# A change to a kernel

A Trainium2 kernel in raw Bass. Each change is traced through the code before it is run; then its result is given, and at the end why.

## The inputs

From the reference program:

~~~python
D_MODEL = 2048
BATCH = 1
SEQ = 256
DEPTH = 1
GRID_W = 64
D_ATTN = D_MODEL // 2
HEAD_DIM = 128
N_ATTN_HEADS = D_ATTN // HEAD_DIM
WIN_R = 8
WIN_C = 16
D_REC = D_MODEL - D_ATTN
REC_BLOCKS = 8
REC_BLOCK_W = D_REC // REC_BLOCKS
CONV_W = 4
C_RG = 8.0
D_IN_PROJ = 3 * D_ATTN + 2 * D_REC
D_FF = -(-8 * D_MODEL // (3 * 256)) * 256
D_PLE = 256
EPS = 1e-6
NEG_INF = -1e9
GLA_HEADS = 4
GLA_DK = 64
GLA_DV = 128
GLA_GATE_RANK = 16
GLA_TAU = 16.0
GLA_CHUNK = 64
DIL_HEADS = 12
DIL_PATTERNS = ((128, 1), (512, 4), (2048, 16))
ROPE_THETA = 500000.0
ROPE_DIM = HEAD_DIM // 4
MASK_VALUE = -1e30
PEER_HEADS = 8
PEER_NKEYS = 128
PEER_NEXPERTS = PEER_NKEYS * PEER_NKEYS
PEER_QDIM = 256
PEER_TOPK = 16
PEER_TOKEN_BLOCK = 128
GLA_QK_W = GLA_HEADS * GLA_DK
GLA_V_W = GLA_HEADS * GLA_DV
DIL_W = DIL_HEADS * HEAD_DIM
MIX_W = GLA_V_W + DIL_W
IN_SPLITS = (GLA_QK_W, GLA_QK_W, GLA_V_W, GLA_GATE_RANK, GLA_GATE_RANK, GLA_V_W, DIL_W, DIL_W, DIL_W)
IN_W = sum(IN_SPLITS)
def setup_inputs(seed=0):
    out = dict(first_inputs(seed))
    for name, value in second_inputs(seed + 1).items():
        if name != "x":
            out[name + "_2"] = value
    return out
def setup_inputs(seed=0):
    import zlib
    import numpy as np
    out = dict(_drawn_inputs(seed))
    spreads = {}
    factors = {'rpb': 4.123,
     'b_rg_a': 8.0,
     'b_rg_i': 8.0,
     'g_attn_out': 3.862,
     'g_rec_out': 3.746,
     'g_mix_post': 2.938,
     'g_ffn_pre': 3.043,
     'g_ffn_post': 3.99,
     'g_ple_pre': 7.586,
     'g_ple_post': 4.067,
     'norm1_g_2': 5.567,
     'gla_up_f_2': 3.262,
     'gla_bias_f_2': 6.991,
     'gla_up_b_2': 3.577,
     'gla_bias_b_2': 7.076,
     'gla_out_g_2': 25.692,
     'q_norm_g_2': 8.0,
     'k_norm_g_2': 8.0,
     'norm2_g_2': 33.68}
    for name, (base, spread) in spreads.items():
        noise = np.random.default_rng([zlib.crc32(name.encode()), seed]).standard_normal(out[name].shape)
        drawn = base * np.exp(spread * noise) if base else spread * noise
        out[name] = jnp.asarray(drawn.astype(out[name].dtype))
    for name, factor in factors.items():
        out[name] = (out[name] * factor).astype(out[name].dtype)
    return out
~~~

## The kernel

This version passes the check below. Parts that the changes do not touch are left out, as marked.

~~~python
import numpy as np
import concourse.bass as bass
from concourse import mybir
from contextlib import ExitStack
F32 = mybir.dt.float32
F32R = mybir.dt.float32r
U32 = mybir.dt.uint32
BF16 = mybir.dt.bfloat16
ALU = mybir.AluOpType
ACT = mybir.ActivationFunctionType
AX = mybir.AxisListType
P = 128
T = 256
TT = T // P
D = 2048
KB = D // P
# ... lines 17 to 19 left out
NCH = 512
# ... lines 21 to 26 left out
NKEY = 128
NT = 192
QT = T - NT
PIECE = 1024
STAGES = [("in1", 80), ("out1", 32), ("ffn", 176), ("down", 88), ("gate", 36), ("in2", 96),
          ("out2", 32), ("query", 32), ("peer_down", 256), ("peer_up", 256)]
ROUND0, _n = {}, 0
for _name, _pieces in STAGES:
    ROUND0[_name] = _n // 4
    _n += _pieces
PIECES = _n
ROUNDS = PIECES // 4
def after(name, pieces):
    return 4 * ROUND0[name] + pieces
# ... lines 41 to 53 left out
def shape_constants():
    c = np.zeros((P, NCONS), np.float32)
    lane = np.arange(P)
    def put(name, a):
        o, w = CONS[name]
        c[:, o:o + w] = np.asarray(a, np.float32).reshape(P, w)
# ... lines 60 to 62 left out
    half = 16
    inv = np.float32(500000.0) ** (-np.arange(half, dtype=np.float32) / np.float32(half))
    ang = (np.arange(T, dtype=np.float32)[:, None] * inv[None, :]).astype(np.float32)
    put("cos", np.cos(ang).reshape(TT, P, half).transpose(1, 0, 2))
    put("sin", np.sin(ang).reshape(TT, P, half).transpose(1, 0, 2))
    put("scan", np.broadcast_to(np.arange(T) % 64 != 0, (P, T)))
# ... lines 69 to 71 left out
    col = np.arange(64)
    start = np.clip(col - 8, 0, 48)
    near = (col[None] >= start[:, None]) & (col[None] < start[:, None] + 16)
    band = np.where(near, 0.0, -1e9)[lane % 64].astype(np.float32)
    q = np.arange(T)
    gap = np.abs(q[:, None] - q[None, :])
    times = (gap <= 64).astype(np.float32) + (gap % 4 == 0) + (gap % 16 == 0)
# ... lines 79 to 85 stand in the diff
        def sem(name):
            return ctx.enter_context(nc.semaphore(name))
        base = -(-nc.sbuf_base // 32) * 32
        ctx.enter_context(nc.sbuf_tensor("whole", [P, (nc.sbuf_top - nc.sbuf_base - 32) // 4], F32))
        def place(name, shape, at, dt=F32):
            return nc.alloc_sbuf_tensor_at(name, shape, dt, offset=base + at)
        cons_sb = place("cons_sb", [P, NCONS], 0)
        cols_sb = place("cols_sb", [P, NCOLS], NCONS * 4)
        X_AT = 8032
        STATS = 320
        small = place("small", [P, STATS], X_AT - 4 * STATS)
        rbc = place("rbc", [P, T], 4608)
        dg = place("dg", [P, TT, P], 5632)
        assert (NCONS + NCOLS) * 4 <= 4608 and 5632 + 1024 <= X_AT - 4 * STATS
        i_t, j_t = (place(n, [P, T], 1024 * k) for k, n in enumerate(("i_t", "j_t")))
# ... lines 101 to 105 left out
        assert 4096 + 1536 * HOTS + 512 <= X_AT
        RING_AT = X_AT + 32768
        W_AT = RING_AT + 40960
        assert base + W_AT + 131072 <= nc.sbuf_usable_end, (base, nc.sbuf_usable_end)
        xx = place("xx", [P, KB, 2, T], X_AT, F32R)
        xh, xl = xx[:, :, 0, :], xx[:, :, 1, :]
        raw = place("raw", [P, 4, PIECE], RING_AT)
        hi = place("hi", [P, 4, PIECE], RING_AT + 16384, F32R)
        lo = place("lo", [P, 2, PIECE], RING_AT + 32768, F32R)
        hx = place("hx", [P, TT, D], W_AT)
        xn = place("xn", [P, TT, D], W_AT + 16384)
# ... lines 117 to 127 left out
        ps = ctx.enter_context(nc.psum_tensor("ps", [P, 8, 512], F32))
        loaded = [sem(f"loaded{k}") for k in range(4)]
        hi_done, unit_used, half_used = sem("hi_done"), sem("unit_used"), sem("half_used")
        lo_done = [sem(f"lo_done{k}") for k in range(4)]
        free_d, free_a = sem("free_d"), sem("free_a")
        x_hi, x_lo = sem("x_hi"), sem("x_lo")
        dch, ach = sem("dve_chain"), sem("act_chain")
# ... lines 135 to 170 left out
        out_stored = sem("out_stored")
# ... lines 172 to 181 left out
        hot_i_done = sem("hot_i_done")
        act_gated = sem("act_gated")
        gate_split = sem("gate_split")
        gated_done, hh_done, hl_done = sem("gated_done"), sem("hh_done"), sem("hl_done")
        fin_done = sem("fin_done")
# ... lines 187 to 193 stand in the diff
        def xr(n):
            return ps[:, 4 + n % 4, 0:XRW]
        t_z0 = place("t_z0", [P, 8, T], Z_AT)
        xc = place("xc", [P, 8, T], Z_AT + 8320)
# ... lines 198 to 216 left out
        sq_sum, sq_one = (place(n, [P, T], A1 + 14336 + 1024 * k)
                          for k, n in enumerate(("sq_sum", "sq_one")))
        y = place("y", [P, TT, D], W_AT + 16384)
        gbc = place("gbc", [P, D], W_AT + 32768)
# ... lines 221 to 249 left out
        GZ = Z_AT + 36864
# ... lines 251 to 262 left out
        wgd = place("wgd", [P, KB, 32], GZ + 28672)
        wgd_h = place("wgd_h", [P, KB, 32], GZ + 28672 + 2048, F32R)
        wgd_l = place("wgd_l", [P, KB, 32], GZ + 28672 + 4096, F32R)
        gd_t = place("gd_t", [32, T], GZ + 28672 + 6400)
        up = place("up", [32, 512], GZ + 28672 + 7424)
# ... lines 268 to 279 left out
        qry_t = place("qry_t", [P, KB, T], W2_AT)
        keys_t = place("keys_t", [P, KB, NKEY], W2_AT + 16384)
        sc_rest = place("sc_rest", [P, 32, NKEY], W2_AT + 24576)
# ... lines 283 to 287 left out
        top_u = place("top_u", [P, 32, 16], R_AT + 2048, U32)
        best = place("best", [P, 16, 16], R_AT + 6144)
        pos = place("pos", [P, 16, 16], R_AT + 7168, U32)
        pos_a = place("pos_a", [P, 16, 16], R_AT + 8192, U32)
        pos_b = place("pos_b", [P, 16, 16], R_AT + 9216, U32)
        route = place("route", [P, 3, 256], R_AT + 12288)
        top_ps = ps[:, 4, :].rearrange("p (n k) -> p n k", k=16)
        top_i = ps[:, 5, :].rearrange("p (n k) -> p n k", k=16)
        pos_f = ps[:, 6, :].rearrange("p (c n) -> p c n", c=2)
        RSUM = 296
# ... lines 298 to 310 stand in the diff
        key_f = place("key_f", [P, 2, QT], TAB_AT + 1536)
        lane = place("lane", [P, 1], TAB_AT + 2048)
        lo_x = place("lo_x", [P, 2, PIECE], X_AT, F32R)
        def lo_up(k):
# ... lines 315 to 328 stand in the diff
        def tokens_of(m):
            return slice(HOTS * m, HOTS * m + HOTS)
        def gated_before(j):
            return 0 if j < GATE0 else HOTS * min(2 * (j - GATE0) + 1, GROUPS)
        hx_end = place("hx_end", [P, TT, D], X_AT + 8192)
        class Chain:
# ... lines 335 to 346 left out
            def link(self, ins):
                self.inc(ins)
                self.wait()
            def enter(self, reg, per):
                self.reg, self.per, self.k = reg, per, 0
            def leave(self, times):
                assert self.k == self.per, (self.k, self.per)
# ... lines 354 to 373 left out
        def _(sp):
            x_in = x.rearrange("(a p) n -> p a n", a=TT)
            def x_part(c):
                f = slice(c * NCH, (c + 1) * NCH)
                sp.dma_start(hx[:, :, f], x_in[:, :, f]).then_inc(got_x[c], 16)
            def first_piece(c):
                sp.dma_start(raw[:, c, :], stream[c]).then_inc(loaded[c], 16)
            sp.dma_start(hx[:, :, 0:T], x_in[:, :, 0:T]).then_inc(got_first_x, 16)
            sp.dma_start(raw[:, 0, 0:NCH], stream[0][:, 0:NCH]).then_inc(got_first, 16)
            sp.dma_start(raw[:, 0, NCH:], stream[0][:, NCH:]).then_inc(loaded[0], 16)
            sp.dma_start(hx[:, :, T:NCH], x_in[:, :, T:NCH]).then_inc(got_x[0], 16)
            first_piece(1)
            x_part(1)
            first_piece(2)
# ... lines 388 to 406 stand in the diff
                first_of_all = first and k == 0
                pool.wait_ge(*((first_hi, 1) if first_of_all else (hi_done, i * 4 + (k + 1))))
                for half, used in enumerate((half_used, unit_used)):
                    if first_of_all and half:
                        pool.wait_ge(hi_done, 1)
                    if not (first and k < 2):
                        pool.wait_ge(used, i * 4 + (k - 1))
                    n = slice(half * NCH, (half + 1) * NCH)
                    nc.gpsimd.tensor_tensor(lo[:, k % 2, n], raw[:, k, n],
                                            hi[:, k, n].bitcast(F32), ALU.subtract)\
                        .then_inc(lo_done[k], 1)
            for k in range(4):
                take_lo(0, k, True)
            with pool.Fori(1, UP0) as i:
                for k in range(4):
                    take_lo(i, k, False)
            def up_lo(r):
                pool.wait_ge(hi_done, (UP0 + r) * 4 + 1)
                for half, used in enumerate((half_used, unit_used)):
                    pool.wait_ge(used, (UP0 + r) * 4 - (3 if r else 1))
                    n = slice(half * NCH, (half + 1) * NCH)
                    nc.gpsimd.tensor_tensor(lo_up(0)[:, n], raw[:, 0, n],
                                            hi[:, 0, n].bitcast(F32), ALU.subtract)\
                        .then_inc(lo_done[0], 1)
            def fetch_act(q):
                nc.gpsimd.indirect_dma_start(
# ... lines 433 to 457 stand in the diff
            act.dma_start(cons_sb[:, 0:P], cons[:, 0:P]).then_inc(got_ident, 16)
            act.dma_start(cols_sb[:], cols).then_inc(got_cols, 16)
            act.wait_ge(idle_set, 1)
            nc.scalar.activation(st(WARM), idle[:, 0:1], ACT.Sqrt)
            ahead = set()
            def take_hi(i, k, first=False):
                if isinstance(i, int) and (i, k) in ahead:
                    return
                act.wait_ge(loaded[k], i * 16 + 16)
                if not first:
                    act.wait_ge(unit_used, i * 4 + (k - 3))
                nc.scalar.activation(hi[:, k, :], raw[:, k, :], ACT.Copy).then_inc(hi_done, 1)
# ... lines 470 to 478 left out
            def x_squares(n, c):
# ... lines 480 to 485 left out
                for tt in range(TT):
                    if (n, c, tt) == (4, 3, 1):
                        act.wait_ge(h_new, 16)
                    f = slice(c * NCH, (c + 1) * NCH)
# ... lines 490 to 501 left out
            def norm(n, gain, following):
# ... lines 503 to 507 left out
                else:
# ... lines 509 to 513 left out
                    act.wait_ge(loaded[0], 16)
                    nc.scalar.activation(hi[:, 0, NCH:], raw[:, 0, NCH:], ACT.Copy)\
                        .then_inc(hi_done, 1)
                    act.dma_start(cons_sb[:, P:], cons[:, P:]).then_inc(got_const, 16)
# ... lines 518 to 541 left out
            act.dma_start(wg[:], w_gates).then_inc(got_wg, 16)
            act.dma_start(band_sb[:], band).then_inc(got_wg, 16)
# ... lines 544 to 575 left out
            def bias_load():
                act.wait_ge(gates_done, 4)
                act.dma_start(bias[:], rpb).then_inc(got_bias, 16)
# ... lines 579 to 658 left out
            def first_gain(c):
                f = slice(c * NCH, (c + 1) * NCH)
                act.dma_start(gbc[:, f], gains[0, :, f]).then_inc(got_first_gain[c], 16)
            first_gain(0)
            def post_squares(name):
                ends = OUT1_ENDS if name == "out1" else [22 * (c + 1) for c in range(4)]
                a0 = {"out1": 8, "down": 56}[name]
                def squares(where):
# ... lines 667 to 669 left out
                    for tt in range(TT):
                        if where == 3 and tt == 0:
                            act.wait_ge(last_tt, 1 + (name == "down"))
                        elif where == 3 or tt == 0:
                            act.wait_ge(unit_used, after(name, ends[where]))
# ... lines 675 to 721 left out
            act.dma_start(gbc[:], gains[1]).then_inc(got_gain, 16)
# ... lines 723 to 725 left out
            for c in range(4):
# ... lines 727 to 730 left out
                if c == 3:
                    act.wait_ge(unit_used, after("down", 66 + 3))
                    act.dma_start(p_sb[:], p_t).then_inc(got_ple, 16)
# ... lines 734 to 744 left out
            def sigmoids(c):
                if c < 3:
                    act.wait_ge(unit_used, after("gate", 9 * c + 9))
# ... lines 748 to 751 left out
                for tt in range(TT):
                    if c == 3:
                        act.wait_ge(*((unit_used, after("gate", 35)) if tt else (last_tt, 3)))
# ... lines 755 to 762 left out
            def second_loads():
                act.dma_start(wgd[:], w_gd).then_inc(got_in2, 16)
                act.dma_start(up[:], up_fb).then_inc(got_in2, 16)
                act.dma_start(qkg[:], qk_gain).then_inc(got_in2, 16)
                act.dma_start(qkc[:], qk_cols).then_inc(got_in2, 16)
            for c in range(4):
# ... lines 769 to 772 left out
                for u in range(9 * c + 4, 9 * c + 9):
                    take_hi(r0 + u // 4, u % 4)
                    if u == 8:
                        act.wait_ge(h_new, 8)
                        act.dma_start(gbc[:], gains[2]).then_inc(got_gain, 16)
# ... lines 778 to 809 left out
            def silu_r():
                act.wait_ge(unit_used, after("in2", 24))
# ... lines 812 to 816 left out
            def qk_squares(c):
                act.wait_ge(unit_used, after("in2", 32 + 8 * c))
# ... lines 819 to 845 left out
            def dil_load():
                act.wait_ge(g_pe, 7)
                act.dma_start(dil_sb[:], dil).then_inc(got_dil, 16)
# ... lines 849 to 904 left out
            def expert_gelu(j):
# ... lines 906 to 919 left out
                nc.scalar.activation(to, v[:, NT:T], ACT.Gelu_apprx_tanh).then_inc(free_a, 1)
# ... lines 921 to 971 left out
            act.wait_ge(unit_used, after("peer_up", 0))
            act.dma_start(hx_end[:], spill).then_inc(got_h, 16)
            act.wait_ge(act_gated, 128 - GATE0)
            for r in range(1, UPS):
                for k in range(4):
                    take_hi(UP0 + r, k)
                if r + 1 < UPS:
                    act.wait_ge(unit_used, after("peer_up", 4 * r))
                    hidden_hi(r + 1)
        @block.vector
        def _(dve):
# ... lines 983 to 985 left out
            def x_rest(n, gain, *kbs):
                for kb in kbs:
                    dve.wait_ge(x_hi, 16 * BUILD[n] + kb + 1)
                    V.scalar_tensor_tensor(out=xl[:, kb, :], in0=tr_slot(kb % 8),
                                           scalar=col(gain, kb), in1=xh[:, kb, :].bitcast(F32),
                                           op0=ALU.mult, op1=ALU.subtract).then_inc(x_lo, 1)
            def x_scale(n, rows):
# ... lines 993 to 1007 left out
                dve.wait_ge(rr_done, rows + 1)
                V.tensor_copy(rbc[:], ps[:, 4, 0:T]).then_inc(rbc_done, 1)
                dve.wait_ge(rbc_done, rows + 1)
# ... lines 1011 to 1017 left out
            def first_block(name, b):
                if b < 3:
                    dve.wait_ge(first_done, 3 * ("in1", "ffn", "in2", "query").index(name) + b + 1)
                else:
                    dve.wait_ge(unit_used, after(name, 8))
            def block_sum(b, to):
                if b < 4:
                    first_block("in1", b)
                else:
                    dve.wait_ge(unit_used, after("in1", 2 * b + 2))
# ... lines 1028 to 1096 left out
            def v_copy(c):
                dve.wait_ge(unit_used, after("in1", 40 + 8 * c))
# ... lines 1099 to 1216 left out
            def mo_lo(branch, blocks):
                src, to, kb0 = ((xc, xrec, 8), (attn_t, xx, 0))[branch]
                for n in blocks:
                    dve.wait_ge(mo_ready, 3 + n // 2 if branch else 1 + n // 4)
                    dve.wait_ge(x_hi, 16 + 8 * branch + n + 1)
                    V.scalar_tensor_tensor(out=to[:, n, 1, :], in0=src[:, n, :],
                                           scalar=col("g_mo", kb0 + n),
                                           in1=to[:, n, 0, :].bitcast(F32), op0=ALU.mult,
                                           op1=ALU.subtract).then_inc(x_lo, 1)
# ... lines 1226 to 1296 left out
            def post_chunks(name, n):
                for c in range(3):
                    dve.wait_ge(got_gain if n else got_first_gain[c], 16)
                    dve.wait_ge(free_a, {"out1": 8, "down": 56}[name] + c + 1)
# ... lines 1301 to 1348 left out
            def hidden(f, s, first=False):
                if first:
                    first_block("ffn", 2 * f)
                else:
                    dve.wait_ge(unit_used, f * 4 + after("ffn", 2))
# ... lines 1354 to 1360 left out
                else:
                    dve.wait_ge(unit_used, f * 4 + after("ffn", 4))
# ... lines 1363 to 1373 left out
                V.tensor_tensor(hid_l[:, bass.ds(f, 1), :].rearrange("p a t -> p (a t)")
# ... lines 1375 to 1377 left out
                                ALU.subtract).then_inc(free_d, 1)
# ... lines 1379 to 1387 left out
            for c in range(4):
# ... lines 1389 to 1391 left out
                for tt in range(TT):
                    dve.wait_ge(sig_done, 2 * c + tt + 1)
                    if c == 3:
                        dve.wait_ge(*((unit_used, after("gate", 36)) if tt else (emb_tt, 1)))
# ... lines 1396 to 1446 left out
            def n_copy(n, to):
                dve.wait_ge(unit_used, after("in2", 16 + 8 * n))
# ... lines 1449 to 1533 left out
            def states(d):
                dve.wait_ge(g_pe, 5 + d)
                for n in range(3):
                    c = n if d == 0 else 3 - n
                    for half in range(2):
                        at, m = inc_at(d, c, half), 2 * d + half
                        for hd in range(2):
                            rows = slice(64 * hd, 64 * hd + 64)
# ... lines 1542 to 1591 left out
            for kb in range(4):
                dve.wait_ge(x_hi, 80 + kb + 1)
                V.scalar_tensor_tensor(out=xg[:, kb, 1, :], in0=tr_slot(kb), scalar=col("g_gla", kb),
                                       in1=xg[:, kb, 0, :].bitcast(F32), op0=ALU.mult,
                                       op1=ALU.subtract).then_inc(x_lo, 1)
            k_copy(2)
            n_copy(8, lambda tt: vn[:, tt, 0:NCH])
            def head_out2(h):
                dve.wait_ge(x_hi, 80 + 4 + h + 1)
                V.tensor_tensor(xq[:, h, 1, :], ps[:, 7, 0:T], xq[:, h, 0, :].bitcast(F32),
                                ALU.subtract).then_inc(x_lo, 1)
# ... lines 1603 to 1616 left out
            for c in range(4):
                for tt in range(TT):
                    if c == 3 and tt == 0:
                        dve.wait_ge(last_tt, 4)
                    elif c == 3 or tt == 0:
                        dve.wait_ge(unit_used, after("out2", (15, 16, 24, 32)[c]))
# ... lines 1623 to 1633 left out
            V.tensor_scalar(st(MS, 2), st(SS, 2), 1.0 / D, EPS, ALU.mult, ALU.add).then_inc(ms_done, 1)
# ... lines 1635 to 1654 left out
            for b in range(KB):
                if b < 4:
                    first_block("query", b)
                else:
                    dve.wait_ge(unit_used, after("query", 2 * b + 2))
                V.tensor_reduce(qry_t[:, b, :], both_sums(b % 4), AX.X, ALU.add)\
                    .then_inc(free_d, 1)
            def early_sums(*js):
                for j in js:
                    dve.wait_ge(unit_used, after("peer_down", 2 * j + 2))
# ... lines 1665 to 1749 left out
            lanes = key_f[:].rearrange("p c q -> p (c q)")
# ... lines 1751 to 1760 left out
            V.tensor_tensor(gate_t[:, :, 1], ps[:, 6, 0:T], gate_t[:, :, 0].bitcast(F32),
                            ALU.subtract).then_inc(routed, 1)
# ... lines 1763 to 1781 left out
            def block_sums(j):
                dve.wait_ge(unit_used, after("peer_down", 2 * j + 2))
# ... lines 1784 to 1788 left out
            def gate_tokens(m):
# ... lines 1790 to 1798 left out
                v = gm[:, j:NKEY, tokens_of(m)].rearrange("p j t -> p t j")
                V.tensor_reduce(v, both[:, :, j:NKEY], AX.X, ALU.add)
# ... lines 1801 to 1803 left out
            def hidden_lo(r):
                dve.wait_ge(hh_done, r + 1)
                j, to = 4 * r % NKEY, hg[:, r % 2]
                V.tensor_tensor(to[:, :, 0:P], gm[:, j:j + 4, 0:P],
                                to[:, :, P:2 * P].bitcast(F32), ALU.subtract)
                V.tensor_tensor(to[:, :, P + NT:3 * P], gm[:, j:j + 4, P:NT],
                                to[:, :, 2 * P:P + NT].bitcast(F32), ALU.subtract)\
                    .then_inc(hl_done, 1)
            def slot_tables():
                for s in range(2):
                    to, of = slice(QT * s, QT * (s + 1)), slice(P + QT * s, P + QT * (s + 1))
                    i_s, j_s, g_s = (route[QT:P, c, of] for c in range(3))
                    chain.inc(V.scalar_tensor_tensor(out=key_f[to, 0], in0=j_s, scalar=float(NKEY),
                                                     in1=i_s, op0=ALU.mult, op1=ALU.add))
                    chain.inc(V.scalar_tensor_tensor(out=key_f[to, 1], in0=i_s, scalar=float(NKEY),
# ... lines 1819 to 1827 stand in the diff
            one_hots(1)
            for b in range(GROUPS // 2):
                block_sums(GATE0 + b)
                if 2 * b + 2 < GROUPS:
# ... lines 1832 to 1837 left out
            for j in range(GATE0 + GROUPS // 2, NKEY):
                block_sums(j)
                gate_block(j)
                if j == 104:
                    slot_tables()
                if j in (112, 114):
# ... lines 1844 to 1877 stand in the diff
                v = hx_end[:, tt, c * NCH:(c + 1) * NCH]
                if tt:
                    link(V.tensor_tensor(v[0:QT], ps[0:QT, b, :], v[0:QT], ALU.add))
                    V.tensor_tensor(v[0:QT], ps[QT:P, b, :], v[0:QT], ALU.add).then_inc(fin_done, 1)
                    return
# ... lines 1883 to 1906 stand in the diff
                    dve.wait_ge(unit_used, after("peer_up", 128))
# ... lines 1908 to 1914 stand in the diff
        @block.tensor
        def _(pe):
            M = nc.tensor
            def exact(out_ap, a, b, n, start, stop):
# ... lines 1919 to 1921 left out
            def ready(i, k, half):
                pe.wait_ge(lo_done[k], i * 2 + (half + 1))
# ... lines 1924 to 1930 left out
            def t_block(i, k0, bank, short=False, between=None):
                if short:
                    M.matmul(ps[:, bank, 0:P], ident_2, ident_2, start=True, stop=True)
                for half in range(2):
# ... lines 1935 to 1938 left out
                    for four in range(2):
                        for j in range(4 * four, 4 * four + 4):
                            kb = 8 * half + j
                            wide(kb, bank, hi[:, k, j * P:(j + 1) * P], kb == 0)
                            if j % 4 == 0:
                                ready(i, k, four)
                            ins = rest(kb, bank, lo[:, k % 2, j * P:(j + 1) * P], kb == KB - 1)
                        ins.then_inc((half_used, unit_used)[four], 1)
            def turn_for(n, q, meanwhile=None):
                if q:
                    turn(n, range(2 * q + 2, min(2 * q + 4, KB)))
# ... lines 1950 to 1954 left out
            def first_blocks(i, n, rows, freed=0):
                for q in range(7):
# ... lines 1957 to 1963 left out
                    for j in range(2):
# ... lines 1965 to 1974 left out
                        ins.then_inc((half_used, unit_used)[j], 1)
# ... lines 1976 to 1978 left out
                for b in range(4):
                    if rows is not None and b == 2:
                        pe.wait_ge(got_const, 16)
                        pe.wait_ge(dg_done, rows + 1)
# ... lines 1983 to 1986 left out
                    for j in range(2):
# ... lines 1988 to 1991 left out
                        elif b == 3:
                            ins.then_inc((half_used, unit_used)[j], 1)
            def n_piece(i, k, pair, kb0, first, last, a=None, in_turn=None, between=None):
                ah, al = a or (xh, xl)
                rounded(i, k)
                for j in range(2):
# ... lines 1998 to 2020 left out
                    of_rest(1).then_inc((half_used, unit_used)[j], 1)
# ... lines 2022 to 2220 left out
            def embedding(c, u):
# ... lines 2222 to 2225 left out
                elif c == 1:
                    pe.wait_ge(x_lo, 16 * BUILD[2] + KB)
# ... lines 2228 to 2263 left out
            def scores_in_chunks():
                pe.wait_ge(g_dve, 4)
                for d in range(2):
                    for tt in range(TT):
                        for h in range(4):
                            rows, m = slice(64 * (h % 2), 64 * (h % 2) + 64), 2 * d + h // 2
# ... lines 2270 to 2281 left out
            def increments(d):
                pe.wait_ge(g_dve, 6 + d)
                for n in range(3):
                    c = n if d == 0 else 3 - n
                    rows = slice(64 * (c % 2), 64 * (c % 2) + 64)
# ... lines 2287 to 2290 left out
            def gla_out():
                pe.wait_ge(g_dve, 8)
                for tt in range(TT):
                    for h in range(4):
                        bank, at_ = 4 + 2 * tt + h % 2, (h // 2) * P
                        rows = slice(64 * (h % 2), 64 * (h % 2) + 64)
# ... lines 2297 to 2462 left out
            def up_piece(r, slot, k, half, first=False, last=False):
# ... lines 2464 to 2468 left out
                for n in range(2):
                    if first and half == 0:
                        pe.wait_ge(down_summed, 127 + n)
                    elif first and n == 0:
                        pe.wait_ge(acc_read, 1)
# ... lines 2474 to 2476 left out
                    if last:
# ... lines 2478 to 2482 left out
                        exact(a, (h_a, l_a), (w_h, w_l), NCH, False, True)\
                            .then_inc(bank_done if half else (half_used, unit_used)[n], 1)
# ... lines 2485 to 2489 left out
                    M.matmul(b[0:QT], h_b, w_l, start=False, stop=False)
                    M.matmul(a, h_a, w_l, start=False, stop=False)\
                        .then_inc((half_used, unit_used)[n], 1)
# ... lines 2493 to 2498 left out
            with pe.Fori(1, 15) as i:
# ... lines 2500 to 2502 left out
            with pe.Fori(17, 31) as i:
                up_pair(i, 1)
            up_pair(31, 1, last=True)
def pieces_t(w, blocks):
    w = w.reshape(2, 8, P, -1, P)[:, :, :, blocks]
    return w.transpose(3, 0, 2, 1, 4).reshape(-1, P, PIECE)
def pieces_first(w, blocks):
    w = w.reshape(8, 2, P, -1, P)[:, :, :, blocks]
    return w.transpose(0, 2, 1, 3, 4).reshape(-1, P, PIECE)
def pieces_n(w, first, chunks):
    w = w[:, first:first + chunks * NCH].reshape(-1, 2, P, chunks, NCH)
    return w.transpose(3, 0, 2, 1, 4).reshape(-1, P, PIECE)
def pieces_two(w):
    w = w[:, 0:2 * NCH].reshape(-1, 2, P, 2, NCH)
    return w.transpose(0, 3, 2, 1, 4).reshape(-1, P, PIECE)
def pieces_in_turn(w, order):
    w = w.reshape(-1, 2, P, 4, NCH).transpose(0, 3, 2, 1, 4)
    return np.stack([w[q, c] for q, c in order]).reshape(-1, P, PIECE)
def lay_out(x, p, g_mix_pre, w_in, rpb, conv_w, conv_b, w_rg_a, b_rg_a, w_rg_i, b_rg_i, lam,
# ... lines 2522 to 2524 left out
            k_norm_g_2, w_out_2, norm2_g_2, peer_w_query_2, peer_sub_keys_2, peer_down_2,
            peer_up_2):
    c, band, dil = shape_constants()
    win, win2 = w_in[0], w_in_2[0]
    gate_up = np.stack([pieces_t(w_ffn_gate[0], np.arange(FB)).reshape(FB, 2, P, PIECE),
# ... lines 2530 to 2536 stand in the diff
        pieces_in_turn(w_out[0], [(q, c) for q in range(4, 8) for c in range(2)] + [
            (0, 0), (0, 1), (1, 0), (1, 1), (2, 0), (3, 0), (2, 1), (3, 1)]),
        pieces_n(w_out[0], 2 * NCH, 2),
        pieces_first(np.concatenate([w[0][:, f * P:(f + 1) * P] for f in range(2)
                                     for w in (w_ffn_gate, w_ffn_up)], 1), np.arange(4)),
        gate_up[2:].reshape(-1, P, PIECE), pieces_n(w_ffn_down[0], 0, 4),
        np.concatenate([pieces_n(w_ple_proj[0], 0, 3)[:, None],
                        pieces_n(w_ple_gate[0], 0, 3).reshape(3, 8, P, PIECE)], 1).reshape(-1, P, PIECE),
        pieces_n(w_ple_gate[0], 3 * NCH, 1), pieces_n(w_ple_proj[0], 3 * NCH, 1),
        pieces_first(win2[:, 0:512], np.arange(4)),
# ... lines 2547 to 2555 stand in the diff
                   gla_out_g_2, conv_w, conv_b, b_rg_a, b_rg_i, lam, gla_bias_f_2, gla_bias_b_2)
    col_, row = np.arange(64), np.arange(4)
    gap = col_[None, :] - col_[:, None] + 15
    wide = rpb[0][:, (row[None, :] - row[:, None] + 7)[:, :, None, None],
                  np.clip(gap, 0, 30)[None, None]]
    wide = np.where((gap >= 0) & (gap <= 30), wide, np.zeros((), rpb.dtype))
    wide = wide.transpose(1, 3, 0, 2, 4).reshape(TT, P, HEADS1, T).transpose(1, 2, 0, 3)
    up_fb = np.zeros((32, 512), np.float32)
    up_fb[0:16, 0:256] = gla_up_f_2[0]
    up_fb[16:32, 256:512] = gla_up_b_2[0]
# ... lines 2566 to 2571 stand in the diff
        "dil": dil,
        "x": x[0],
        "rpb": wide,
        "w_gates": np.concatenate([w_rg_a[0].reshape(16, P, P), w_rg_i[0].reshape(16, P, P)])
        .transpose(1, 0, 2),
        "gains": gains,
        "p_t": p[0, 0].T.reshape(2, P, T).transpose(1, 0, 2),
        "w_gd": win2[:, 1024:1056].reshape(KB, P, 32).transpose(1, 0, 2),
        "up_fb": up_fb,
# ... lines 2581 to 2583 left out
        "sub_keys": peer_sub_keys_2[0].transpose(3, 0, 1, 2).reshape(P, KB, NKEY),
    }
def kernel(**inputs):
# ... lines 2587 to 2591 left out
    for name, a in laid.items():
        a = np.ascontiguousarray(a)
        arrays[f"in_{name}"] = a
        args[name] = nc.dram_tensor(f"in_{name}", a.shape, mybir.dt.from_np(a.dtype),
                                    kind="ExternalInput").ap()
    spill = nc.dram_tensor("spill", [P, TT, D], F32).ap()
    side_acts = nc.dram_tensor("side_acts", [P, NKEY, QT], F32).ap()
    out = nc.dram_tensor("out", [T, D], F32, kind="ExternalOutput").ap()
    build(nc, spill=spill, side_acts=side_acts, out=out, **args)
    r = run_bass_kernel_spmd(nc, [arrays], core_ids=[0])
    return r.results[0]["out"].reshape(1, T, D)
~~~

## The check

Each version is built for the chip and then run in the instruction-level simulator with its race detector on. The run must end, and the outputs must be finite and agree with the reference within bounds. A version can fail by a data race, a semaphore race, a deadlock, NaN or inf, wrong values, a read of memory that it has not written, or a refusal by the build. The simulator fills memory that was never written with NaN and refuses most reads of bytes that still belong to an earlier tile.

## Change 1, to the kernel above

~~~diff
--- before.py
+++ after.py
@@ -79,7 +79,7 @@
     times = times.reshape(TT, P, T).transpose(1, 0, 2).astype(np.float32)
     dil = np.stack([np.where(times == 0, -1e30, 0.0), times], 1).astype(np.float32)
     return c, band, dil
-def build(nc, stream, cols, cons, band, dil, x, rpb, w_gates, gains, p_t, w_gd, up_fb,
+def build(nc, stream, up_rows, cols, cons, band, dil, x, rpb, w_gates, gains, p_t, w_gd, up_fb,
           qk_gain, qk_cols, sub_keys, spill, side_acts, out):
     ctx = ExitStack()
     with ctx:
@@ -187,7 +187,7 @@
         side_stored = [sem(f"side_stored{g}") for g in range(4)]
         slots_ready = sem("slots_ready")
         got_act = [sem(f"got_act{g}") for g in range(8)]
-        got_row = [sem(f"got_row{b}") for b in range(5)]
+        got_row = [sem(f"got_row{b}") for b in range(3)]
         row_used, acc_read = sem("row_used"), sem("acc_read")
         block = ctx.enter_context(nc.Block())
         XRW = 260
@@ -298,13 +298,12 @@
         gm = place("gm", [P, NKEY, NT], W_AT)
         F_AT = W_AT + NKEY * NT * 4
         hg = place("hg", [P, 2, 4, 3 * P], F_AT, F32R)
-        rows_in = [place(f"row{b}", [P, PIECE], at) for b, at in enumerate(
-            [F_AT + 12288 + 4096 * b for b in range(3)] +
-            [X_AT + 24576 + 4096 * b for b in range(2)])]
+        rows_in = [place(f"row{b}", [P, D], at) for b, at in enumerate(
+            [F_AT + 12288, F_AT + 20480, X_AT + 24576])]
         SIDE = 16
         side = place("side", [P, SIDE, QT], F_AT + 24576)
         TAB_AT = F_AT + 28672
-        row_up = place("row_up", [P, 2, QT], TAB_AT, U32)
+        row_up = place("row_up", [P, QT], TAB_AT, U32)
         row_act = place("row_act", [P, QT], TAB_AT + 512, U32)
         gate_q, act_q, coef = (place(n, [P, QT], TAB_AT + 768 + 256 * k)
                                for k, n in enumerate(("gate_q", "act_q", "coef")))
@@ -315,14 +314,26 @@
             return lo[:, k, :] if k < 2 else lo_x[:, k - 2, :]
         UP0 = ROUND0["peer_up"]
         UPS = 64
+        HQ = QT // 2
         def rows_at(r):
-            if 3 <= r < 31:
-                return range((r - 3) * QT // 28, (r - 2) * QT // 28)
-            if 33 <= r < 63:
-                return range(QT + (r - 33) * QT // 30, QT + (r - 32) * QT // 30)
+            if 4 <= r < 31:
+                return range((r - 4) * HQ // 27, (r - 3) * HQ // 27)
+            if 33 <= r < 62:
+                return range(HQ + (r - 33) * HQ // 29, HQ + (r - 32) * HQ // 29)
             return range(0)
-        def accum(n):
-            return ps[:, (4, 0)[n // QT]:(4, 0)[n // QT] + 2, :].rearrange("p b n -> p (b n)")
+        def acts_at(r):
+            if r < 3:
+                return range(4 * (r - 1), 4 * r)
+            if r < 23:
+                return range(8 + (r - 3) * 24 // 20, 8 + (r - 2) * 24 // 20)
+            if r < 53:
+                return range(HQ + (r - 23) * HQ // 30, HQ + (r - 22) * HQ // 30)
+            return range(0)
+        def made_by_pool(r, k):
+            return k == 0 and r % 2 == 0
+        def accum(q):
+            b = 0 if q // HQ else 4
+            return ps[:, b:b + 4, :].rearrange("p b n -> p (b n)")
         GATE0 = 48
         GROUPS = NT // HOTS
         iota_ps = ps[:, 7, 0:P]
@@ -388,19 +399,30 @@
             first_piece(3)
             x_part(2)
             x_part(3)
-            with sp.Fori(1, ROUNDS) as i:
+            with sp.Fori(1, UP0) as i:
                 for k in range(4):
                     sp.wait_ge(lo_done[k], i * 2)
                     sp.dma_start(raw[:, k, :], stream[bass.ds(i * 4 + k, 1)].rearrange(
                         "a p n -> p (a n)")).then_inc(loaded[k], 16)
+            for half in range(2):
+                with sp.Fori(0, UPS // 2) as i:
+                    for k in range(4):
+                        sp.wait_ge(lo_done[k], i * 2 + 2 * (UP0 + half * UPS // 2))
+                        sp.dma_start(raw[:, k, :], up_rows[
+                            bass.ds(i * 4 + k, 1), :, half * PIECE:(half + 1) * PIECE].rearrange(
+                            "a p n -> p (a n)")).then_inc(loaded[k], 16)
             for n, b in enumerate((0, 1, 2, 3, 6, 4, 7, 5)):
                 tt, c = out_part(b)
+                lanes = slice(0, QT if tt else P)
+                if n == 4:
+                    sp.wait_ge(acc_read, 2)
+                    sp.dma_start(out[NT:T, :], hx_end[QT:P, 1, :]).then_inc(out_stored, 16)
                 for half in ((0, 2),) if n < 7 else ((0, 1), (1, 2)):
                     sp.wait_ge(fin_done, n + half[0] + 1)
                     f = slice(c * NCH + half[0] * T, c * NCH + half[1] * T)
-                    sp.dma_start(out[tt * P:(tt + 1) * P, f], hx_end[:, tt, f])\
+                    sp.dma_start(out[tt * P:tt * P + lanes.stop, f], hx_end[lanes, tt, f])\
                         .then_inc(out_stored, 16)
-            sp.wait_ge(out_stored, 16 * 9)
+            sp.wait_ge(out_stored, 16 * 10)
         @block.gpsimd
         def _(pool):
             def take_lo(i, k, first):
@@ -433,25 +455,25 @@
                     act_q[:, q:q + 1], None, side_acts.rearrange("i j (t a) -> (i j t) a", a=1),
                     bass.IndirectOffsetOnAxis(ap=row_act[:, q:q + 1], axis=0))\
                     .then_inc(got_act[q // 8], 16)
-            def fetch_row(n):
-                b = n % 5
-                if n >= 5:
-                    pool.wait_ge(row_used, n - 4)
+            def fetch_row(q):
+                if q >= 3:
+                    pool.wait_ge(row_used, q - 2)
                 nc.gpsimd.indirect_dma_start(
-                    rows_in[b][:], None, stream.rearrange("a p n -> (a p) n"),
-                    bass.IndirectOffsetOnAxis(ap=row_up[:, n // QT, n % QT:n % QT + 1], axis=0))\
-                    .then_inc(got_row[b], 16)
+                    rows_in[q % 3][:], None, up_rows.rearrange("j p n -> (j p) n"),
+                    bass.IndirectOffsetOnAxis(ap=row_up[:, q:q + 1], axis=0))\
+                    .then_inc(got_row[q % 3], 16)
             up_lo(0)
             pool.wait_ge(slots_ready, 1)
             for g in range(4):
                 pool.wait_ge(side_stored[g], 16 * 8)
             pool.wait_ge(unit_used, after("peer_up", 0))
             for r in range(1, UPS):
-                for q in range(4 * (r - 1), min(4 * r, QT)):
+                for q in acts_at(r):
                     fetch_act(q)
-                for n in rows_at(r + 1):
-                    fetch_row(n)
-                up_lo(r)
+                for q in rows_at(r + 1):
+                    fetch_row(q)
+                if made_by_pool(r, 0):
+                    up_lo(r)
         @block.scalar
         def _(act):
             chain = Chain(act, ach)
@@ -1819,9 +1841,7 @@
                                                      in1=j_s, op0=ALU.mult, op1=ALU.add))
                     chain.inc(V.tensor_copy(gate_q[to], g_s))
                 chain.wait()
-                for h in range(2):
-                    V.tensor_scalar(row_up[:, h], key_f[:, 0],
-                                    float((4 * UP0 + h * NKEY) * P), None, ALU.add)
+                V.tensor_copy(row_up[:], key_f[:, 0])
                 V.tensor_scalar(row_act[:], key_f[:, 1], float(QT), lane[:, 0:1], ALU.mult,
                                 ALU.add).then_inc(slots_ready, 1)
             one_hots(0)
@@ -1844,34 +1864,34 @@
                     hidden_lo((j - 112) // 2)
             chain.wait()
             def up_lo(r, k):
+                if made_by_pool(r, k):
+                    return
                 dve.wait_ge(hi_done, (UP0 + r) * 4 + (k + 1))
                 if r == 0 and k > 1:
                     dve.wait_ge(unit_used, after("peer_down", 255))
-                for half, used in enumerate((half_used, unit_used)):
-                    if r or k < 2:
-                        dve.wait_ge(used, (UP0 + r) * 4 + (k - 3 if r else k - 1))
-                    n = slice(half * NCH, (half + 1) * NCH)
-                    V.tensor_tensor(lo_up(k)[:, n], raw[:, k, n], hi[:, k, n].bitcast(F32),
-                                    ALU.subtract).then_inc(lo_done[k], 1)
-            def add_row(n):
-                dve.wait_ge(got_row[n % 5], 16 * (n // 5 + 1))
-                c = coef[:, n % QT:n % QT + 1]
-                if n % QT == 0:
-                    V.tensor_scalar(accum(n), rows_in[n % 5][:], c, None, ALU.mult)\
+                if r or k < 2:
+                    dve.wait_ge(unit_used, (UP0 + r) * 4 + (k - 3 if r else k - 1))
+                V.tensor_tensor(lo_up(k), raw[:, k, :], hi[:, k, :].bitcast(F32), ALU.subtract)\
+                    .then_inc(lo_done[k], 2)
+            def add_row(q):
+                dve.wait_ge(got_row[q % 3], 16 * (q // 3 + 1))
+                c = coef[:, q:q + 1]
+                if q % HQ == 0:
+                    V.tensor_scalar(accum(q), rows_in[q % 3][:], c, None, ALU.mult)\
                         .then_inc(row_used, 1)
                     return
-                dve.wait_ge(row_used, n)
-                V.scalar_tensor_tensor(out=accum(n), in0=rows_in[n % 5][:], scalar=c, in1=accum(n),
+                dve.wait_ge(row_used, q)
+                V.scalar_tensor_tensor(out=accum(q), in0=rows_in[q % 3][:], scalar=c, in1=accum(q),
                                        op0=ALU.mult, op1=ALU.add).then_inc(row_used, 1)
             def coefs(g):
                 dve.wait_ge(got_act[g], 16 * 8)
                 f = slice(8 * g, 8 * g + 8)
                 link(V.tensor_tensor(coef[:, f], act_q[:, f], gate_q[:, f], ALU.mult))
             def add_rows_sum(half):
-                dve.wait_ge(row_used, QT * (half + 1))
-                v = hx_end[QT:P, 1, half * PIECE:(half + 1) * PIECE]
-                link(V.tensor_tensor(v, accum(QT * half)[QT:P], v, ALU.add))
-                V.tensor_tensor(v, accum(QT * half)[0:QT], v, ALU.add).then_inc(acc_read, 1)
+                dve.wait_ge(row_used, HQ * (half + 1))
+                v = hx_end[QT:P, 1, :]
+                link(V.tensor_tensor(v, accum(HQ * half)[QT:P], v, ALU.add))
+                V.tensor_tensor(v, accum(HQ * half)[0:QT], v, ALU.add).then_inc(acc_read, 1)
                 dve.wait_ge(acc_read, half + 1)
             def add_residual(b, parts=1):
                 tt, c = out_part(b)
@@ -1883,24 +1903,24 @@
                 for k in range(parts):
                     f = slice(k * NCH // parts, (k + 1) * NCH // parts)
                     V.tensor_tensor(v[:, f], ps[:, b, f], v[:, f], ALU.add).then_inc(fin_done, 1)
-            for k in range(1, 4):
+            for k in range(4):
                 up_lo(0, k)
             for r in range(1, UPS):
                 rows = list(rows_at(r))
-                if r % 2 == 1 and 3 <= r < 19:
-                    coefs((r - 3) // 2)
+                for q in rows:
+                    if q % 8 == 0:
+                        coefs(q // 8)
                 if r == 31:
                     dve.wait_ge(got_h, 16)
                     add_rows_sum(0)
+                up_lo(r, 0)
                 up_lo(r, 1)
-                for n in rows[0:1]:
-                    add_row(n)
+                for q in rows[0:1]:
+                    add_row(q)
                 up_lo(r, 2)
-                for n in rows[1:2]:
-                    add_row(n)
                 up_lo(r, 3)
-                for n in rows[2:]:
-                    add_row(n)
+                for q in rows[1:]:
+                    add_row(q)
                 if r + 1 < UPS:
                     hidden_lo(r + 1)
                 if r == 32:
@@ -1908,7 +1928,8 @@
                     for b in range(4):
                         add_residual(b)
                     chain.wait()
-            add_rows_sum(1)
+                if r == 62:
+                    add_rows_sum(1)
             for n, b in enumerate((6, 4, 7, 5)):
                 dve.wait_ge(bank_done, n + 1)
                 add_residual(b, 2 if b == 5 else 1)
@@ -2530,7 +2551,6 @@
                         pieces_t(w_ffn_up[0], np.arange(FB)).reshape(FB, 2, P, PIECE)], 1)
     rest = np.concatenate([win2[:, 512:1024], win2[:, 1056:]], 1)
     down = peer_down_2[0].reshape(P, NKEY, 2, 8, P).transpose(1, 2, 4, 3, 0)
-    up = peer_up_2[0].reshape(P, NKEY, 2, PIECE).transpose(2, 1, 0, 3)
     stream = np.concatenate([
         pieces_first(win, np.arange(24, 28)), pieces_t(win, np.r_[28:40]), pieces_n(win, 2048, 2),
         pieces_t(win, np.stack([np.arange(8), np.arange(8, 16)], 1).reshape(-1)),
@@ -2547,9 +2567,8 @@
         pieces_n(rest, 0, 11), pieces_two(w_out_2[0]),
         pieces_n(w_out_2[0], 2 * NCH, 2),
         pieces_first(peer_w_query_2[0], np.arange(4)),
-        pieces_t(peer_w_query_2[0], np.arange(4, KB)), down.reshape(-1, P, PIECE),
-        up.reshape(-1, P, PIECE)])
-    assert stream.shape[0] == PIECES
+        pieces_t(peer_w_query_2[0], np.arange(4, KB)), down.reshape(-1, P, PIECE)])
+    assert stream.shape[0] == 4 * ROUND0["peer_up"]
     def columns(*vectors):
         return np.concatenate([v.reshape(-1, P) for v in vectors]).T
     cols = columns(g_mix_pre, g_ffn_pre, g_ple_pre, norm1_g_2, norm2_g_2, g_attn_out, g_rec_out,
@@ -2566,6 +2585,7 @@
     gains = np.stack([np.broadcast_to(g[0], (P, D)) for g in (g_mix_post, g_ffn_post, g_ple_post)])
     return {
         "stream": stream,
+        "up_rows": peer_up_2[0].reshape(P, NKEY, D).transpose(1, 0, 2),
         "cols": cols,
         "cons": c,
         "band": band,
~~~

### Trace

1. Hunks in order.
   - `build` gains `up_rows`.
   - `got_row` goes from 5 to 3 semaphores.
   - `rows_in` goes from five [P,1024] tiles to three [P,2048] tiles. `row_up` becomes [P,QT].
   - `rows_at` and `acts_at` set new schedules with `HQ=32`. `made_by_pool` is new. `accum` now spans four banks, 4-7 then 0-3.
   - SP: the stream loop ends at UP0. Two loops over `up_rows` follow. The output is split by lanes, with 10 stores.
   - Pool: rows of 8 KiB are fetched, and `up_lo` runs for even r only.
   - DVE: `row_up` is written by a copy. `up_lo` increments `lo_done` by 2. `add_row`, `add_rows_sum` and their places in the loop change.
   - Host: `up` leaves the stream and `up_rows` is laid out as [j,i,D].

2. SBUF places. A [P,2048] F32 tile takes 8192 B per partition.
   - Row 0 is F_AT+12288..20480, row 1 is F_AT+20480..28672 and row 2 is X_AT+24576..32768.
   - `hg` takes 2·4·384·4 = 12288 B, so it ends where row 0 begins. `TAB_AT` is F_AT+28672, so row 1 ends there.
   - `hx_end` ends at X_AT+8192+16384 = X_AT+24576, and the ring starts at X_AT+32768.
   - `row_up` takes 256 B, below `row_act` at +512.

3. Does row 1 overwrite `side`, at F_AT+24576..28672? It does overlap it. The first fetch into row 1 is q=1, at Pool r=4 for `rows_at(5)`. Before its loop Pool runs `pool.wait_ge(side_stored[g], 16 * 8)` for all four g. The store lines are left out, but 128 keys at 4 per store give 32 stores, 8 per semaphore, so the waits cover every read of `side`. Row 2 lies on old `xx` bytes, and `unit_used` at `after("peer_up", 0)` comes before it, as does the end of PE's peer_down reads.

4. Schedules.
   - `rows_at(4)` = {0} and `rows_at(30)` = 30..31. `rows_at(33)` = {32} and `rows_at(61)` ends at 64. All 64 are covered.
   - `acts_at`: r=1 gives 0..3, r=2 gives 4..7, r=22 ends at 32 and r=52 ends at 64.
   - `coefs(g)` against its fetches: g=0 is needed at r=4, issued by 2. g=1 is needed at 11, issued by 9. g=2 at 18, by 16. g=3 at 25, by 22. g=4 at 33, by 30. g=5 at 41, by 37. g=6 at 48, by 45. g=7 at 55, by 52. None waits for a fetch of a later Pool step.

5. Row ring. Fetch q waits for `row_used >= q-2`, which is the completion of `add_row(q-3)`, the last reader of buffer q%3. `add_row` waits for 16·(q//3+1). With q=3, `got_row[0]` must reach 32, and its second DMA is issued only after the first was consumed. Two DMAs on one semaphore are never in flight, so the full-count rule in the Trainium skill's DMA page is kept.

6. Can Pool and DVE wait on each other? Pool step r fetches `rows_at(r+1)` before its `up_lo(r)`.
   - The largest q needs q-3. With at most two rows per step, q-3 is at latest `rows[0]` of step r.
   - DVE reaches `rows[0]` after `up_lo(r,1)`, which needs `unit_used` 4r-2 and `hi_done` 4r+2, both relative to UP0. Neither depends on Pool's lo of round r.
   - The rows that DVE adds at r were fetched at Pool r-1, before Pool's `up_lo(r-1)`.
   - At r=32 Pool fetches q=32, needing `row_used` 30, already reached by r=30. No cycle appears.

7. `lo_done[0]` now has two incrementers. Can they mix?
   - Odd r on DVE waits for `unit_used >= 4(UP0+r)-3`, so PE has finished piece 0 of round r-1 and had waited for Pool's second increment.
   - Even r on Pool waits for the same counts. PE's `ready` for round r-1 could pass only after DVE's +2. The order therefore runs through PE.
   - The jump of 2 meets both `i*2+1` and `i*2+2`, after one instruction that writes both halves.
   - The Trainium skill's overview says that compute semaphores increment by 1. Is +2 refused? It is the one new kind of operand on this semaphore, and nothing printed shows a refusal. It remains a small risk.

8. DVE's single `up_lo` drops the `half_used` wait and keeps the `unit_used` wait, which is the stronger one because both halves of a slot precede it. For r=0, k=1 waits for 4·UP0, the last use of lo slot 1. k=2,3 wait for peer_down 255 as before. k=0 returns at once and Pool's separate `up_lo(0)` makes it.

9. PSUM. Rows 0..31 accumulate in banks 4-7 at r=4..30.
   - The final output order shows that half 0 of PE's work is in banks 0-3 and half 1 in 4-7. PE's first half-1 piece waits for `acc_read` 1, incremented at r=31 after both reads.
   - Rows 32..63 use banks 0-3 from r=33, after the wait for unit 128 and the four `add_residual` calls at r=32. `coefs(4)` adds a chained wait in between.
   - Could ACT still read bank 6 or 7 at r=4? DVE has by then waited for `hh_done` at a later point of ACT's strict FIFO than the gelus, and for the side stores.
   - `iota_ps` in bank 7 is read by `one_hots`, long before.
   - The STT has one PSUM tensor input, `accum`, with the row and the coefficient in SBUF. The output is fp32. Both are legal, and multi-bank spans were already in use.

10. Arithmetic. `key_f[:,0]` is j·128+i. `up_rows` is [j,i,D], so "(j p) n" gives that row. Summing over all 64 q in two groups of 32 equals the sum over all slots, and each group adds into `hx_end[QT:P,1,:]`. The second sum, at r=62, waits for `row_used` 64, complete at r=61. `row_up` is written before the instruction that raises `slots_ready`, on the in-order engine.

11. SP. UP0 = 828/4 = 207, and the stream holds 828 pieces. The up loops wait for 2·(207+32·half)+2i, continuing the old count. i·4+k reaches 127. The slice has a=1, which merges as before. `loaded` keeps rising by 16 per round, as ACT's absolute waits expect.

12. Outputs. For tt=1 the stores take lanes 0..63, rows 128..191. The extra store takes rows 192..255 after `acc_read` 2. Stores number 8+1+1 = 10, as waited. `fin_done` covers the tt=1 lanes 0..63, and `hx_end` lanes 64..127 have no other pending writer.

13. Weighing. No fault was found. The riskiest new access is row 1 over `side`, closed by the four `side_stored` waits. Next are the four-bank accumulators, closed by `acc_read` and unit 128. The remaining doubt is the increment of 2 and the left-out users of banks 6 and 7. The forecast is a pass.

Verdict before the run: it passes the check (chance of passing: 80 in 100).

### Result

The version passed the check. It also gave the right result on a Trainium2 chip.

## Why change 1 passed

A near version failed with a data race:

~~~text
RaceCondition: Single-core race (core 0)
READ(hx_end_159) without proper synchronization with prior op WRITE(hx_end_159) which is DVE instruction #2441, but this READ is only synchronized with DVE instructions through #2438. The current op is SDMA packets on HWDGE queue of SP (qSPDynamicHW) engines 0,1,2,3,4,5,6,7,8,9,10,11,12,13,14,15 (#1092 on engine 0).
Prior Instruction I-10256 : DVE TensorTensor wait:S[row_used]>=64 out=[dt.float32@hx_end_159_set+264192:[[4096, 64], [1, 2048]]] in=[dt.float32@ps_set+262144:[[4096, 64], [1, 2048]], dt.float32@hx_end_159_set+264192:[[4096, 64], [1, 2048]]] op=AluOpType.add  update:S[dve_chain]++1
[cut]
~~~

From that version to this one:

~~~diff
--- before.py
+++ after.py
@@ -414,10 +414,14 @@
             for n, b in enumerate((0, 1, 2, 3, 6, 4, 7, 5)):
                 tt, c = out_part(b)
+                lanes = slice(0, QT if tt else P)
+                if n == 4:
+                    sp.wait_ge(acc_read, 2)
+                    sp.dma_start(out[NT:T, :], hx_end[QT:P, 1, :]).then_inc(out_stored, 16)
                 for half in ((0, 2),) if n < 7 else ((0, 1), (1, 2)):
                     sp.wait_ge(fin_done, n + half[0] + 1)
                     f = slice(c * NCH + half[0] * T, c * NCH + half[1] * T)
-                    sp.dma_start(out[tt * P:(tt + 1) * P, f], hx_end[:, tt, f])\
+                    sp.dma_start(out[tt * P:tt * P + lanes.stop, f], hx_end[lanes, tt, f])\
                         .then_inc(out_stored, 16)
-            sp.wait_ge(out_stored, 16 * 9)
+            sp.wait_ge(out_stored, 16 * 10)
         @block.gpsimd
         def _(pool):
~~~

The easiest place to break is the output store of the second token block. `add_rows_sum` now adds all 2048 columns of `hx_end[QT:P, 1, :]` at both calls, the second at `if r == 62:`. `fin_done` already reaches 4 from the residuals added at r=32, so it says nothing about that second sum.

In the near version the store took `hx_end[:, tt, f]`, all lanes, behind `fin_done` alone. The message fits: the write waits for `row_used` 64 and covers 64 partitions and 2048 columns. SP's last ring wait, `lo_done` 540, shows DVE finished through `up_lo(62, 3)`. `hidden_lo(63)` has two instructions and the sum comes third, which fits #2438 against #2441. The reading store is not named; likely it is a tt=1 store among the first four, since a `fin_done` of 5 comes after the sum.

This version stores only lanes 0..63 there, and sends lanes 64..127 after `sp.wait_ge(acc_read, 2)`. Before the change each sum covered one `PIECE` of columns: the first came before r=32, the second before the last four residuals, so `fin_done` covered both.

The rule, from message and code: a DMA needs a wait that follows every write of its bytes by another engine. The near version on a chip: not run.

The trace in hindsight. The forecast was right. Step 12 decided it: it splits the lanes and rests rows 192..255 on `acc_read` 2, with `fin_done` covering only lanes 0..63. It did not show that `fin_done` 4 precedes the sum at r=62, and step 13 ranked other accesses as riskier. The passes in the simulator and on the chip settle the doubt of step 7 about an increment of 2. Step 3 inferred the number of side stores, and step 9 the users of banks 6 and 7 and the ACT order, from left-out lines.

To carry over. When an accumulation is regrouped so that its last add covers columns whose output store used to follow an earlier add, check that each store waits on a semaphore raised after that last add, lane by lane.
